# A change to a kernel

A Trainium2 kernel in raw Bass. Each change is traced through the code before it is run; then its result is given, and at the end why.

## The inputs

From the reference program:

~~~python
D_MODEL = 1024
BATCH = 1
SEQ = 512
DEPTH = 1
SB_HEADS = 8
SB_HEAD_DIM = 64
SB_WIDTH = SB_HEADS * SB_HEAD_DIM
Q_BLOCK = 128
CONV_WIDTH = D_MODEL // 2
CONV_K = 3
MEM_LEN = 256
MEM_HEADS = 4
MEM_HEAD_DIM = D_MODEL // MEM_HEADS
FFN_HIDDEN = -(-8 * D_MODEL // (3 * 256)) * 256
EPS = 1e-6
IN_SPLITS = (SB_WIDTH, SB_WIDTH, SB_WIDTH, CONV_WIDTH, CONV_WIDTH, CONV_WIDTH, D_MODEL, D_MODEL)
IN_WIDTH = sum(IN_SPLITS)
GRID_W = 64
CTX_LEN = 256
N_MIXERS = 2
N_MOD = 6
NORM_EPS = 1e-6
NA_HEADS = 16
NA_HEAD_DIM = D_MODEL // NA_HEADS
NA_WIN_H = 8
NA_WIN_W = 16
HY_FILTER_WIDTH = 64
HY_EMB_DIM = 33
HY_BANDS = (HY_EMB_DIM - 1) // 2
HY_SHORT_WIDTH = 3
HY_DECAY_TARGET = 1e-2
HY_SHORT_DECAY_PCT = 0.3
HY_LONG_DECAY_PCT = 1.5
D_FF = 2816
FFN_CONV_WIDTH = 3
_drawn_inputs = setup_inputs
def setup_inputs(seed=0):
    out = dict(first_inputs(seed))
    for name, value in second_inputs(seed + 1).items():
        if name != "x":
            out[name + "_2"] = value
    return out
def setup_inputs(seed=0):
    import zlib
    import numpy as np
    out = dict(_drawn_inputs(seed))
    spreads = {}
    factors = {'norm_mem_q': 8.0,
     'norm_mem_kv': 7.546,
     'l0_norm1_2': 8.0,
     'l0_na_q_gain_2': 8.0,
     'l0_na_k_gain_2': 8.0,
     'l0_na_rpb_2': 8.0,
     'l0_ffn_conv_b_2': 29.532,
     'l0_norm2_2': 7.713}
    for name, (base, spread) in spreads.items():
        noise = np.random.default_rng([zlib.crc32(name.encode()), seed]).standard_normal(out[name].shape)
        drawn = base * np.exp(spread * noise) if base else spread * noise
        out[name] = __import__('jax').numpy.asarray(drawn.astype(out[name].dtype))
    for name, factor in factors.items():
        out[name] = (out[name] * factor).astype(out[name].dtype)
    return out
~~~

## The kernel

This version passes the check below. Parts that the changes do not touch are left out, as marked.

~~~python
from contextlib import ExitStack
import numpy as np
import concourse.bass as bass
from concourse import mybir
F32 = mybir.dt.float32
F32R = mybir.dt.float32r
ACT = mybir.ActivationFunctionType
ALU = mybir.AluOpType
AX = mybir.AxisListType
P = 128
SEQ, MEM, CTX, D = 512, 256, 256, 1024
KT = D // P
TT = SEQ // P
SB_HEADS, SB_DIM = 8, 64
MEM_HEADS, MEM_DIM = 4, 256
# ... lines 16 to 24 left out
LAYERS = [("v", 2, 2048), ("qk", 4, 2048), ("gates", 8, 2048), ("conv_in", 4, 2048), ("conv_gate", 2, 2048),
# ... lines 26 to 28 left out
          ("na_qkv", 12, 2048), ("na_o", 4, 2048),
          ("nup0", FH, 2048), ("ndown0", KT, FH * P), ("nup1", FH, 2048), ("ndown1", KT, FH * P)]
# ... lines 31 to 35 left out
def layer_table():
    table, at = {}, 0
    for n, (name, units, size) in enumerate(LAYERS):
        after = LAYERS[n + 1][2] if n + 1 < len(LAYERS) else 0
        table[name] = (at, units, size, after)
        at += units
    return table
def over(eng, n, base, body):
    if n <= 4:
        for i in range(n):
            body(i, (base + i) % 2, i == n - 1)
        return
    m = (n - 1) // 2 * 2
    with eng.Fori(0, m, 2) as i:
        body(i, base % 2, False)
        body(i + 1, (base + 1) % 2, False)
    for i in range(m, n):
        body(i, (base + i) % 2, i == n - 1)
# ... lines 54 to 65 stand in the diff
    c = np.zeros((P, C_ALL), np.float32)
    r = np.arange(P)
    c[:, C_IDENT:C_IDENT + P] = np.eye(P)
    c[:, C_TRI:C_TRI + P] = np.where(r[:, None] >= r[None, :], -1.0, 0.0)
    c[:, C_ONES:C_ONES + P] = -1.0
# ... lines 71 to 82 left out
def program(nc, t, consts, out):
    tab = layer_table()
    n_units = sum(x[1] for x in tab.values())
    ctx = ExitStack()
    with ctx:
        base = 16512
        def place(name, off, shape, dt=F32):
            return nc.alloc_sbuf_tensor_at(name, shape, dt, offset=base + 4 * off)
        xT = place("xT", 0, [P, KT, SEQ])
        raw = [place(f"w_raw{s}", 4096 + 2048 * s, [P, 2048]) for s in range(2)]
        whi = [place(f"w_hi{s}", 8192 + 2048 * s, [P, 2048], F32R) for s in range(2)]
        wlo = [place(f"w_lo{s}", 12288 + 2048 * s, [P, 2048], F32R) for s in range(2)]
        h_hi = place("h_hi", 16384, [P, KT, SEQ], F32R)
        h_lo = place("h_lo", 20480, [P, KT, SEQ], F32R)
# ... lines 97 to 100 left out
        small = place("small", 25936, [P, 432])
        G = 26368
# ... lines 103 to 121 left out
        tb = [place("tb0", G + 9728, [P, 512]), place("tb1", G + 24064, [P, 512])]
# ... lines 123 to 189 left out
        modv = small[:, 72:136]
        gain1, gain2, gain1c = (small[:, x:x + 8] for x in (136, 144, 152))
# ... lines 192 to 222 left out
        bias = [place(f"bias{b}", off, [P, 4, 256]) for b, off in enumerate((4096 + 2048 * v_last, 5120 + 2048 * v_last, G + 2048))]
        mb_in = [place(f"mb_in{b}", G + 21760 + 384 * b, [P, 8, 48]) for b in range(2)]
        mb = [place(f"mb{b}", G + 22528 + 768 * b, [P, 3, 256]) for b in range(2)]
        qd = [place(f"qd{b}", G + 24576 + 1024 * b, [P, 2, SEQ], F32R) for b in range(2)]
        an_hi = place("an_hi", G + 0, [P, FH, SEQ], F32R)
        gs = place("gs", G + 5632, [P, 2, 516])
# ... lines 229 to 234 stand in the diff
        PITCH = 15 * 48
        TABLE = NA_HEADS * PITCH
        COPY = TABLE + 32
        rpb_scr = nc.dram_tensor("rpb_scr", (16 * COPY + 16,), F32)
        bias_scr = nc.dram_tensor("bias_scr", (GRID_H, 16, NA_HEADS, GRID_H * 48), F32).ap()
        masked_scr = nc.dram_tensor("masked_scr", (P, NA_HEADS, 3 * 256), F32).ap()
        ps = ctx.enter_context(nc.psum_tensor("ps", [P, 8, 512], F32))
        def bank(n, cols=512):
            return ps[:, n, 0:cols]
        def sem(name):
            return ctx.enter_context(nc.semaphore(name))
        w_dma = [sem(f"w_dma{s}") for s in range(2)]
        w_hi, w_lo, pe_done, evac = sem("w_hi"), sem("w_lo"), sem("pe_done"), sem("evac")
# ... lines 248 to 252 left out
        stat_ps, std_done, rstd_done, r_ps = sem("stat_ps"), sem("std_done"), sem("rstd_done"), sem("r_ps")
        ht, hhi, hlo = sem("ht"), sem("hhi"), sem("hlo")
# ... lines 255 to 260 left out
        z_ps, z_abs, z_exp, z_ln, sp_done, sp_hi, sp_lo = (sem(n) for n in (
            "z_ps", "z_abs", "z_exp", "z_ln", "sp_done", "sp_hi", "sp_lo"))
        tri_ps, wt_done, wt_hi, wt_lo, pv_ps, o_hi_done, o_lo_done = (sem(n) for n in (
            "tri_ps", "wt_done", "wt_hi", "wt_lo", "pv_ps", "o_hi_done", "o_lo_done"))
# ... lines 265 to 284 left out
        q_spill, q_spill_last, vc_ps, vo_done = sem("q_spill"), sem("q_spill_last"), sem("vc_ps"), sem("vo_done")
        qd_in = [sem(f"qd_in{b}") for b in range(2)]
        vt_in = [sem(f"vt_in{b}") for b in range(3)]
        mb_stored = [sem(f"mb_stored{b}") for b in range(2)]
        mb_built = sem("mb_built")
        bias_in = [sem(f"bias_in{b}") for b in range(3)]
# ... lines 291 to 296 stand in the diff
        def vm_bank(s):
            return bank(2 * s).rearrange("p (r n) -> p r n", r=2)
        sb_scores = ps[:, 4:7, :].rearrange("p b n -> p (b n)")[:, 0:1280]
        def v_banks(s):
            return ps[:, 2 * s:2 * s + 2, :].rearrange("p b (q n) -> p (b q) n", q=2)
        squares_of = dict(mix=sq_mix, mem_o=sq, down1=sq, na_o=sq)
        sums_of = dict(mix=sqacc_mix, mem_o=sqacc, down1=sqacc, na_o=sqacc)
# ... lines 304 to 325 left out
        def spill_values(eng, i, x):
# ... lines 327 to 329 left out
            for r in range(2):
                eng.dma_start(to[r], src[64 * r:64 * r + 64, 0:4, :].bitcast(F32)).then_inc(done, 16)
            eng.dma_start(v_scr[x, SEQ:, cols].rearrange("(q p) f -> p q f", p=P), src[:, 4:6, :].bitcast(F32)).then_inc(done, 16)
# ... lines 333 to 345 left out
        def vector_loads(eng):
            for rows, r0, name, n in VECTORS:
# ... lines 348 to 350 left out
                eng.dma_start(rows[r0:r0 + n, :], flat.rearrange("(r p) -> r p", p=P)).then_inc(vec_in, 16)
# ... lines 352 to 357 left out
        def _(sp):
# ... lines 359 to 368 left out
            def pair_layer(name, w, col0=0, after_first=None):
                b, n, _, _ = tab[name]
                def body(i, s, last):
                    dst = raw[s][:, :].rearrange("p (k n) -> p k n", n=256)
                    load(b + i, s, [(dst[:, 4 * g:4 * g + 4, :], w[:, 4 * g:4 * g + 4, at(i * 256 + col0, 256)])
                                    for g in range(2)])
                    if after_first and i == 0:
                        after_first()
                over(sp, n, b, body)
            def two_layer(name, w, col_a, col_b):
                b, n, _, _ = tab[name]
                def body(i, s, last):
                    dst = raw[s][:, :].rearrange("p (k n) -> p k n", n=256)
                    load(b + i, s, [(dst[:, :, 128 * g:128 * g + 128], w[:, :, at(i * 128 + c, 128)])
                                    for g, c in enumerate((col_a, col_b))])
                over(sp, n, b, body)
            def down_layer(name, w, k0):
                b, n, _, _ = tab[name]
                def body(i, s, last):
                    dst = raw[s][:, 0:FH * P].rearrange("p (k n) -> p k n", n=P)
                    load(b + i, s, [(dst[:, lo:hi, :], w[:, k0 + lo:k0 + hi, at(i * 128, 128)])
                                    for lo, hi in ((0, 6), (6, FH))])
# ... lines 391 to 500 left out
        def _(act):
# ... lines 502 to 504 left out
            def split_w(u, s, size):
                act.wait_ge(w_dma[s], 16 * u + (32 if s == 0 else 16))
                if not isinstance(u, int) or u >= 2:
                    act.wait_ge(pe_done, u - 1)
                act.activation(whi[s][:, 0:size], raw[s][:, 0:size], ACT.Copy).then_inc(w_hi, 1)
            def next_split(name, i, s, last):
                b, _, size, after = tab[name]
                if not last or after:
                    split_w(b + i + 1, 1 - s, after if last else size)
# ... lines 514 to 563 left out
            for i in range(n):
# ... lines 565 to 567 left out
                for m in range(2):
                    act.activation(qk_hi[:, 2 * i + m, :], bank(2 * s + m), ACT.Copy,
                                   scale=SB_DIM ** -0.5 if i < 2 else 1.0).then_inc(split_hi, 1)
# ... lines 571 to 631 left out
            def mod_multiply(name, i):
# ... lines 633 to 639 left out
                for k in range(KT):
                    last = act.activation(mod_tmp[:, k, :], mod_raw[c % 2][:, k, :], ACT.Copy,
                                          scale=silu_c[:, 8 * vec + k:8 * vec + k + 1])
                last.then_inc(mod_mul, 1)
            def squares(name, per, after=None, walk=over):
                b, n, _, _ = tab[name]
                sq = squares_of[name]
                def body(i, s, last):
                    next_split(name, i, s, last)
                    mod_multiply(name, i)
                    act.wait_ge(evac, b + i + 1)
                    for m in range(per):
                        act.activation(sq[:, at(m if per == 2 else s, 1), :], xT[:, at(i * per + m), :],
                                       ACT.Square).then_inc(x_sq, 1)
                    if after:
                        after(i)
                walk(act, n, b, body)
# ... lines 657 to 666 left out
            for i in range(n):
# ... lines 668 to 674 left out
                for m in range(2):
                    act.activation(km_hi[:, 2 * i + m, :], bank(2 * s + m, MEM), ACT.Copy).then_inc(split_hi, 1)
            def mem_v_high(u, head):
                act.wait_ge(pe_done, u + 1)
                act.activation(vm_hi[:, :, 256 * head:256 * head + 256], vm_bank(u % 2), ACT.Copy).then_inc(vm_hi_done, 1)
            def mem_q_high(i):
                u = tab["mem_q"][0] + i
                act.wait_ge(pe_done, u + 1)
                if i >= 2:
                    act.wait_ge(ms_ps, i - 1)
                for m in range(2):
                    act.activation(qm_hi[i % 2][:, m, :], bank(2 * (u % 2) + m), ACT.Copy,
                                   scale=MEM_DIM ** -0.5).then_inc(split_hi, 1)
# ... lines 688 to 693 left out
            def mem_prob_high(g):
                act.wait_ge(mp_ps, g + 1)
                act.activation(pt_hi[:, :, :], ps[:, 6:8, :], ACT.Copy).then_inc(mp_hi, 1)
            def mem_out(g):
                for m in range(2):
                    act.wait_ge(mo_ps, 2 * g + m + 1)
                    act.activation(h_hi[:, 2 * g + m, :], bank(6 + m), ACT.Copy).then_inc(mo_hi, 1)
# ... lines 701 to 737 left out
            def x_squares(i):
                for m in range(2):
                    act.activation(sq[:, m, :], xT[:, 2 * i + m, :], ACT.Square).then_inc(x_sq, 1)
            def x_gain_high(i):
                for k in (2 * i, 2 * i + 1):
                    act.activation(xg_hi[:, k, :], xT[:, k, :], ACT.Copy, scale=vcol(V_FFN + k)).then_inc(hhi, 1)
# ... lines 744 to 754 left out
            def up(name, count):
                b, n, _, _ = tab[name]
                def body(i, s, last):
                    mod_sum_high(name, i)
                    if count or i:
                        next_split(name, i, s, last)
                    mod_multiply(name, i)
                    act.wait_ge(gate_scaled, count + i + 1)
                    act.activation(sg[:, at(s), :], sg[:, at(s), :], ACT.Silu).then_inc(silu_done, 1)
                    act.wait_ge(af_done, count + i + 1)
                    act.activation(a_hi[:, at(i), :], af[:, at(s), :], ACT.Copy).then_inc(a_hi_done, 1)
                each(act, n, b, body)
# ... lines 767 to 769 left out
            for i in range(n):
                mod_sum_high("down0", i)
                next_split("down0", i, (b + i) % 2, i == n - 1)
# ... lines 773 to 776 left out
            for i in range(n):
                mod_sum_high("down1", i)
                next_split("down1", i, (b + i) % 2, i == n - 1)
                mod_multiply("down1", i)
                act.wait_ge(evac, b + i + 1)
                act.activation(sq[:, i % 2, :], xT[:, i, :], ACT.Square).then_inc(x_sq, 1)
                act.activation(sq_fin[:, i % 2, :], xT[:, i, :], ACT.Square, scale=vcol(V_FIN + i)).then_inc(x_sq, 1)
                if i == 5:
                    act.wait_ge(hc_t, KT)
                    act.activation(hc_hi[:, :, :], ctxT[:, :, :], ACT.Copy).then_inc(hc_h, 1)
            next_split("na_qkv", 0, tab["na_qkv"][0] % 2, False)
            act.wait_ge(eps_sq_done, 1)
            act.wait_ge(stat_ps, 3)
# ... lines 790 to 798 stand in the diff
            def na_exp(g):
                tau = g % 4
                act.wait_ge(ns_max, g + 1)
                if g >= 4:
                    act.wait_ge(np_ps, g - 3)
                act.activation(sc[:, tau, :], bank(score_bank(g)), ACT.Exp, bias=na_nmax[:, tau:tau + 1], scale=-1.0,
                               accum_out=na_den[:, tau:tau + 1]).then_inc(ns_exp, 1)
            def na_raw(head):
# ... lines 807 to 812 left out
                rows = slice(64 * half, 64 * half + 64)
                act.activation(q_raw[rows, a, :].rearrange("p (r t c) -> p t r c", t=4, c=16),
                               bank(6 + half)[0:64, :].rearrange("p (t r c) -> p t r c", t=4, r=8), ACT.Copy).then_inc(no_out, 1)
            def na_last_high(half):
                act.wait_ge(no_ps, NA_HEADS - 1 + half)
                rows, a = slice(64 * half, 64 * half + 64), KT - 1
                act.activation(q_hi[rows, a, :].rearrange("p (r t c) -> p t r c", t=4, c=16),
                               bank(6 + half)[0:64, :].rearrange("p (t r c) -> p t r c", t=4, r=8), ACT.Copy).then_inc(no_out, 1)
            def head_squares(i, job):
                act.wait_ge(evac, tab["na_qkv"][0] + i)
                x = slice(2 * job["j"], 2 * job["j"] + 2)
# ... lines 824 to 827 left out
            def head_squares_high(job):
# ... lines 829 to 831 left out
                act.activation(job["sq_hi"][:, :], job["sq"][:, :], ACT.Copy).then_inc(hn_sh, 1)
# ... lines 833 to 844 left out
            def head_factors(i, job):
# ... lines 846 to 855 left out
                act.activation(job["rs"][:, :], job["rs"][:, :], ACT.Exp, scale=-0.5).then_inc(hn_rd, 1)
            b, n, _, _ = tab["na_qkv"]
            for i in range(n):
# ... lines 859 to 871 left out
                if i >= 8:
# ... lines 873 to 888 left out
                    act.activation(to[:, 4:6, :], bank(4 + s).rearrange("p (q n) -> p q n", q=2), ACT.Copy).then_inc(vo_done, 1)
                    if i == n - 1:
                        next_split("na_qkv", i, s, True)
                    act.wait_ge(pe_done, b + i + 1)
                    act.activation(to[:, 0:4, :], v_banks(s), ACT.Copy).then_inc(vo_done, 1)
                if i == 9:
                    act.preload_act_table(ACT.Exp)
            for g in range(NA_G):
# ... lines 897 to 899 left out
                act.activation(np_hi[:, g % 2, :], bank(prob_bank(g)), ACT.Copy).then_inc(np_h, 1)
                if g % 4 == 1 and g > 4:
                    if g // 4 < NA_HEADS - 1:
                        na_raw(g // 4 - 1)
                    else:
# ... lines 905 to 926 stand in the diff
            up_conv("nup1", FH)
            b, n, _, _ = tab["ndown1"]
            over(act, n, b, lambda i, s, last: next_split("ndown1", i, s, last))
        @block.vector
        def _(dve):
            v = nc.vector
            def split_w(u, s, size):
                dve.wait_ge(w_hi, u + 1)
                v.tensor_tensor(wlo[s][:, 0:size], raw[s][:, 0:size], whi[s][:, 0:size].bitcast(F32),
                                ALU.subtract).then_inc(w_lo, 1)
            def next_split(name, i, s, last):
                b, _, size, after = tab[name]
                if not last or after:
                    split_w(b + i + 1, 1 - s, after if last else size)
            def low(out, full, high):
                return v.tensor_tensor(out, full, high.bitcast(F32), ALU.subtract)
            def norm_apply(n, gain, ks=range(KT)):
                def lo(k):
                    dve.wait_ge(hhi, KT * n + k + 1)
                    low(h_lo[:, k, :], (tb if n else tb_mix)[k % 2][:, :], h_hi[:, k, :]).then_inc(hlo, 1)
                for k in ks:
                    if k >= 2:
                        dve.wait_ge(hlo, KT * n + k - 1)
                    v.scalar_tensor_tensor((tb if n else tb_mix)[k % 2][:, :], xT[:, k, :], vcol(gain + k), bank(6),
                                           ALU.mult, ALU.mult).then_inc(ht, 1)
# ... lines 952 to 957 left out
            def norm_spread(n):
                dve.wait_ge(r_ps, n + 2)
            dve.wait_ge(vec_T, 1)
            v.tensor_copy(vecA[:, 0:8], bank(7)[:, 0:8]).then_inc(vec_sb, 1)
            def x_gain_lo(k):
                dve.wait_ge(xT_act, X_HIGH[k])
                v.scalar_tensor_tensor(xg_lo[:, k, :], bank(k), vcol(V_MIX + k), xg_hi[:, k, :].bitcast(F32),
                                       ALU.mult, ALU.subtract).then_inc(xT_dve, 1)
# ... lines 966 to 968 left out
            for j in range(2):
                w = slice(512 * j, 512 * j + 512)
                dve.wait_ge(split_hi, j + 1)
                low(wlo[0][:, w], raw[0][:, w], whi[0][:, w]).then_inc(xT_dve, 1)
                x_gain_lo(2 + j)
            dve.wait_ge(w_hi, 1)
            low(wlo[0][:, 1024:2048], raw[0][:, 1024:2048], whi[0][:, 1024:2048]).then_inc(w_lo, 1)
            for k in range(4, KT):
                x_gain_lo(k)
            for k in (2, 4, 6):
                v.tensor_copy(xT[:, k, :], bank(k)).then_inc(xT_dve, 1)
# ... lines 980 to 999 left out
            dve.wait_ge(r_ps, 1)
# ... lines 1001 to 1012 left out
            def sb_softplus(g):
                dve.wait_ge(z_ln, g + 1)
                v.scalar_tensor_tensor(sbT[:, :], sb_scores, 0.0, sbT[:, :], ALU.max, ALU.add).then_inc(sp_done, 1)
                if g:
                    dve.wait_ge(pv_ps, g)
                dve.wait_ge(sp_done, g + 1)
                v.tensor_copy(sb_hi[:, :], sbT[:, :]).then_inc(sp_hi, 1)
                dve.wait_ge(sp_hi, g + 1)
                low(sb_lo[:, :], sbT[:, :], sb_hi[:, :]).then_inc(sp_lo, 1)
# ... lines 1022 to 1024 left out
            for i in range(SB_HEADS):
                dve.wait_ge(wt_done, i + 1)
                v.tensor_copy(sb_hi[:, :], sbT[:, :]).then_inc(wt_hi, 1)
                dve.wait_ge(wt_hi, i + 1)
                low(sb_lo[:, :], sbT[:, :], sb_hi[:, :]).then_inc(wt_lo, 1)
                s = (b + i) % 2
                dve.wait_ge(pe_done, b + i + 1)
# ... lines 1032 to 1034 left out
                v.tensor_copy(sig[:, :, i, :], ps[:, 2 * s:2 * s + 2, :]).then_inc(evac, 1)
# ... lines 1036 to 1039 left out
                low(qk_lo[rows, i // 2, :], bank(7)[rows, :], qk_hi[rows, i // 2, :]).then_inc(o_lo_done, 1)
# ... lines 1041 to 1142 left out
            def update(name, per, norm=None, gate=None, after=None, walk=over):
                b, n, _, _ = tab[name]
                sq, sqacc = squares_of.get(name), sums_of.get(name)
                def body(i, s, last):
                    mod_sum_low(name, i)
                    next_split(name, i, s, last)
                    mod_sum(name, i)
                    dve.wait_ge(pe_done, b + i + 1)
                    for m in range(per):
                        x = xT[:, at(i * per + m), :]
                        y = ps[:, 2 * s + m:2 * s + m + 1, :]
                        if gate is None:
                            r = v.tensor_tensor(x, x, y, ALU.add)
                        else:
                            r = v.scalar_tensor_tensor(x, y, modv[:, at(i * per + (gate + m))], x, ALU.mult, ALU.add)
                    r.then_inc(evac, 1)
                    for m in range(0 if norm is None else per):
                        dve.wait_ge(x_sq, i * per + (KT * norm + m + 1))
                        dve.wait_ge(x_acc, i * per + ((KT + 1) * norm + m + 1))
                        v.tensor_tensor(sqacc[:, :], sqacc[:, :], sq[:, m if per == 2 else s, :], ALU.add).then_inc(x_acc, 1)
                    if after:
                        after(i)
                if norm is not None:
                    v.memset(sqacc[:, :], 0.0).then_inc(x_acc, 1)
                walk(dve, n, b, body)
# ... lines 1168 to 1223 left out
            def mem_prob_low(g):
                dve.wait_ge(mp_hi, g + 1)
                low(pt_lo[:, :, :], ps[:, 6:8, :], pt_hi[:, :, :]).then_inc(mp_lo, 1)
# ... lines 1227 to 1264 left out
            def x_sums(i):
                for m in range(2):
                    dve.wait_ge(x_sq, KT + 2 * i + m + 1)
                    dve.wait_ge(x_acc, KT + 1 + 2 * i + m + 1)
                    v.tensor_tensor(sqacc[:, :], sqacc[:, :], sq[:, m, :], ALU.add).then_inc(x_acc, 1)
            def x_gain_low(i):
                for k in (2 * i, 2 * i + 1):
                    dve.wait_ge(hhi, 2 * KT + k + 1)
                    v.scalar_tensor_tensor(xg_lo[:, k, :], xT[:, k, :], vcol(V_FFN + k), xg_hi[:, k, :].bitcast(F32),
                                           ALU.mult, ALU.subtract).then_inc(hlo, 1)
            v.memset(sqacc[:, :], 0.0).then_inc(x_acc, 1)
            for i in range(4):
                dve.wait_ge(pe_done, o0 + i + 1)
# ... lines 1278 to 1291 left out
            v.tensor_copy(r_ffn[:, :, :], ps[:, 6:7, :]).then_inc(r_ffn_done, 1)
            dve.wait_ge(r_ffn_done, 1)
            def up(name, count):
                b, n, _, _ = tab[name]
                def body(i, s, last):
                    mod_sum_low(name, i)
                    if count or i:
                        next_split(name, i, s, last)
                    mod_sum(name, i)
                    dve.wait_ge(pe_done, b + i + 1)
                    v.tensor_tensor(sg[:, at(s), :], ps[:, 2 * s:2 * s + 1, :], r_ffn[:, :, :], ALU.mult).then_inc(gate_scaled, 1)
                    v.tensor_tensor(af[:, at(s), :], ps[:, 2 * s + 1:2 * s + 2, :], r_ffn[:, :, :], ALU.mult).then_inc(up_scaled, 1)
                    dve.wait_ge(up_scaled, count + i + 1)
                    dve.wait_ge(silu_done, count + i + 1)
                    v.tensor_tensor(af[:, at(s), :], af[:, at(s), :], sg[:, at(s), :], ALU.mult).then_inc(af_done, 1)
                    dve.wait_ge(a_hi_done, count + i + 1)
                    low(a_lo[:, at(i), :], af[:, at(s), :], a_hi[:, at(i), :]).then_inc(evac, 1)
# ... lines 1309 to 1318 left out
            for i in range(n):
                mod_sum_low("down1", i)
                next_split("down1", i, (b + i) % 2, i == n - 1)
# ... lines 1322 to 1326 left out
                if i == 6:
                    dve.wait_ge(hc_h, 1)
                    low(hc_lo[:, :, :], ctxT[:, :, :], hc_hi[:, :, :]).then_inc(hc_l, 1)
                dve.wait_ge(pe_done, b + i + 1)
                v.tensor_tensor(xT[:, i, :], xT[:, i, :], bank(2 * ((b + i) % 2)), ALU.add).then_inc(evac, 1)
                for m, (total, part) in enumerate(((sqacc, sq), (sqacc_fin, sq_fin))):
                    dve.wait_ge(x_sq, 2 * KT + 2 * i + m + 1)
                    dve.wait_ge(x_acc, 2 * (KT + 1) + 2 * i + m + 2)
                    v.tensor_tensor(total[:, :], total[:, :], part[:, i % 2, :], ALU.add).then_inc(x_acc, 1)
            next_split("na_qkv", 0, tab["na_qkv"][0] % 2, False)
            dve.wait_ge(std_done, 3)
            v.reciprocal(rstd, std).then_inc(rstd_done, 1)
            dve.wait_ge(std_done, 4)
            v.reciprocal(rstd0[:, 0:4], std0[:, 0:4]).then_inc(rstd_done, 1)
            norm_spread(2)
            def norm_apply_shifted(n, gain, shift, tb):
                def lo(k):
                    dve.wait_ge(hhi, KT * n + k + 1)
                    v.scalar_tensor_tensor(h_lo[:, k, :], tb[k % 2][:, :], modv[:, shift + k:shift + k + 1],
                                           h_hi[:, k, :].bitcast(F32), ALU.add, ALU.subtract).then_inc(hlo, 1)
                for k in range(KT):
                    if k >= 2:
                        dve.wait_ge(hlo, KT * n + k - 1)
                    v.scalar_tensor_tensor(tb[k % 2][:, :], xT[:, k, :], gain[:, k:k + 1], bank(6),
                                           ALU.mult, ALU.mult).then_inc(ht, 1)
                    if k:
                        lo(k - 1)
                lo(KT - 1)
            norm_apply_shifted(3, gain1, 0, tb3)
            def na_den_step(g):
                dve.wait_ge(ns_exp, g + 1)
                v.reciprocal(na_rden[:, g % 4:g % 4 + 1], na_den[:, g % 4:g % 4 + 1]).then_inc(ns_rden, 1)
            def na_last_low(half):
                dve.wait_ge(no_out, NA_HEADS - 1 + half)
                rows, a = slice(64 * half, 64 * half + 64), KT - 1
                v.tensor_tensor(q_lo[rows, a, :].rearrange("p (r t c) -> p t r c", t=4, c=16),
                                bank(6 + half)[0:64, :].rearrange("p (t r c) -> p t r c", t=4, r=8),
                                q_hi[rows, a, :].bitcast(F32).rearrange("p (r t c) -> p t r c", t=4, c=16),
                                ALU.subtract).then_inc(no_last_lo, 1)
            def na_max(g):
# ... lines 1367 to 1374 left out
                v.tensor_tensor_reduce(out=o, in0=o, in1=bias[head % 3][:, kind:4:3 - kind, :], scale=1.0, scalar=3.0e38,
                                       op0=ALU.add, op1=ALU.min, accum_out=na_nmax[:, tau:tau + 1]).then_inc(ns_max, 1)
# ... lines 1377 to 1387 left out
            def head_squares_low(job):
                dve.wait_ge(hn_sh, job["n"] + 1)
                low(job["sq_lo"][:, :], job["sq"][:, :], job["sq_hi"][:, :]).then_inc(hn_sl, 1)
# ... lines 1391 to 1404 left out
            for i in range(n):
# ... lines 1406 to 1419 left out
                if i in (9, 10):
                    dve.wait_ge(r_ps, 5)
                    for k in range(4 * i - 36, 4 * i - 32):
                        v.scalar_tensor_tensor(xT[:, k, :], xT[:, k, :], vcol(V_FIN + k), bank(7), ALU.mult, ALU.mult).then_inc(xfin, 1)
# ... lines 1424 to 1429 left out
                if i >= 8:
# ... lines 1431 to 1437 left out
                    if i == n - 1:
                        next_split("na_qkv", i, s, True)
                if i >= 8:
                    dve.wait_ge(vo_done, 2 * (i - 8) + 2)
                else:
                    dve.wait_ge(pe_done, b + i + 1)
                x_banks = ps[:, 2 * s:2 * s + 2, :]
                c_bank = bank(4 + s).rearrange("p (a n) -> p a n", a=2)
                j = 2 * (i % 4)
                if i >= 8:
                    low(to[0][:, 0:4, :], v_banks(s), to[1][:, 0:4, :]).then_inc(evac, 1)
# ... lines 1449 to 1457 left out
            for g in range(NA_G):
                if 1 < g + 1 < NA_G:
                    na_den_step(g + 1)
                if g + 3 < NA_G:
                    na_max(g + 3)
                dve.wait_ge(np_h, g + 1)
                low(np_lo[:, g % 2, :], bank(prob_bank(g)), np_hi[:, g % 2, :]).then_inc(np_l, 1)
                if g == NA_G - 3:
# ... lines 1466 to 1486 stand in the diff
                        dve.wait_ge(gc_step, 3 * i + (3 * count + tap))
# ... lines 1488 to 1497 stand in the diff
            update("ndown1", 1, gate=40)
            for n in range(2 * TT):
                dve.wait_ge(out_T, n + 1)
                v.tensor_copy(out_rows[:, n // 2, 512 * (n % 2):512 * (n % 2) + 512], bank(n)).then_inc(out_sb, 1)
        @block.tensor
        def _(pe):
            mm = nc.tensor.matmul
            def product(o, w_h, w_l, x_h, x_l, first, last, **kw):
                mm(o, w_h, x_h, start=first, stop=False, **kw)
                mm(o, w_h, x_l, start=False, stop=False, **kw)
                return mm(o, w_l, x_h, start=False, stop=last, **kw)
            def unit(u):
                pe.wait_ge(w_lo, u + 1)
                if not isinstance(u, int) or u >= 2:
                    pe.wait_ge(evac, u - 1)
            def pair_unit(u, s, x_h, x_l, cols=SEQ, arrive=None):
                unit(u)
                for k in range(KT):
                    if arrive:
                        arrive(k)
                    for m in range(2):
                        w = slice(256 * k + 128 * m, 256 * k + 128 * m + 128)
                        last = product(bank(2 * s + m, cols), whi[s][:, w], wlo[s][:, w], x_h[:, k, :], x_l[:, k, :],
                                       k == 0, k == KT - 1)
                last.then_inc(pe_done, 1)
            def pair_layer(name, x_h, x_l, cols=SEQ, arrive=None):
                b, n, _, _ = tab[name]
                if arrive:
                    pair_unit(b, b % 2, x_h, x_l, cols, arrive)
                    if n <= 4:
                        for i in range(1, n):
                            pair_unit(b + i, (b + i) % 2, x_h, x_l, cols)
                    else:
                        over(pe, n - 1, b + 1, lambda i, s, last: pair_unit(b + 1 + i, s, x_h, x_l, cols))
                else:
                    over(pe, n, b, lambda i, s, last: pair_unit(b + i, s, x_h, x_l, cols))
            def down_layer(name, source, a_hi):
                b, n, _, _ = tab[name]
                def body(i, s, last, follow=False):
                    unit(b + i)
                    for k in range(FH):
                        if follow:
                            pe.wait_ge(evac, tab[source][0] + k + 1)
                        w = slice(128 * k, 128 * k + 128)
                        r = product(bank(2 * s), whi[s][:, w], wlo[s][:, w], a_hi[:, k, :], a_lo[:, k, :],
                                    k == 0, k == FH - 1)
                    r.then_inc(pe_done, 1)
                body(0, b % 2, False, follow=True)
                over(pe, n - 1, b + 1, lambda i, s, last: body(i + 1, s, last))
            def norm_stats(n, acc):
                pe.wait_ge(x_acc, acc)
                for q in range(TT):
                    last = mm(bank(7)[:, q:q + 1], (sqacc if n else sqacc_mix)[:, q * P:q * P + P], one, start=True, stop=True)
                last.then_inc(stat_ps, 1)
            def norm_spread(n):
                pe.wait_ge(rstd_done, n + 1)
                for q in range(TT):
                    last = nc.tensor.transpose(bank(6)[:, q * P:q * P + P], rstd[:, q:q + 1].to_broadcast([P, P]), ident)
                last.then_inc(r_ps, 1)
            def mod_totals(name, i):
# ... lines 1558 to 1565 left out
                mm(o, r_ones, mod_low[j % 2][:, :], start=False, stop=True).then_inc(mod_ps, 1)
# ... lines 1567 to 1575 left out
            for i in range(n):
# ... lines 1577 to 1583 left out
                for k in range(KT):
# ... lines 1585 to 1588 left out
                    if i == 1 and k == 4:
# ... lines 1590 to 1592 left out
                        last.then_inc(r_ps, 1)
# ... lines 1594 to 1597 left out
                last.then_inc(pe_done, 1)
# ... lines 1599 to 1605 left out
            pair_unit(b, b % 2, h_hi, h_lo, arrive=lambda k: pe.wait_ge(hlo, k + 1))
# ... lines 1607 to 1850 left out
            def na_scores(g):
# ... lines 1852 to 1864 left out
                mm(o, qd[head % 2][:, 1, P * tau:P * tau + P], keys, start=False, stop=True).then_inc(ns_ps, 1)
# ... lines 1866 to 1890 left out
            for i in range(n):
# ... lines 1892 to 1895 left out
                for k in range(KT):
                    if i == 0:
                        pe.wait_ge(hlo, 3 * KT + k + 1)
# ... lines 1899 to 1901 left out
                    for m in range(2 if i < 8 else 0):
                        w = slice(256 * k + 128 * m, 256 * k + 128 * m + 128)
                        last = product(bank(2 * s + m), whi[s][:, w], wlo[s][:, w], h_hi[:, k, :], h_lo[:, k, :],
# ... lines 1905 to 1912 left out
                    if i == 9 and k == 2:
# ... lines 1914 to 1916 left out
                        r.then_inc(r_ps, 1)
# ... lines 1918 to 1921 left out
                last.then_inc(pe_done, 1)
            for g in range(NA_G):
                na_transpose(g)
                if g == 0:
                    pe.wait_ge(evac, b + n)
                    na_scores(3)
                if g + 4 < NA_G:
                    na_scores(g + 4)
                if g:
# ... lines 1931 to 1939 stand in the diff
            pe.wait_ge(evac, n_units)
            for n in range(TT):
                for k in range(KT):
                    last = nc.tensor.transpose(bank(2 * n + k // 4)[:, (k % 4) * P:(k % 4) * P + P],
                                               xT[:, k, n * P:n * P + P], ident)
                    if k % 4 == 3:
                        last.then_inc(out_T, 1)
        @block.gpsimd
        def _(pool):
# ... lines 1949 to 1956 left out
            with pool.Fori(0, 16, 1) as c:
                pool.dma_start(scr[at(c * (COPY + 1), TABLE)].rearrange("(p n) -> p n", p=120),
# ... lines 1959 to 1967 left out
            pool.wait_ge(hlo, KT)
# ... lines 1969 to 1997 left out
            def normalise(g):
                pool.wait_ge(ns_rden, g + 1)
                pool.tensor_tensor(sc[:, g % 4, :], sc[:, g % 4, :], na_rden[:, g % 4:g % 4 + 1].to_broadcast([P, 512]),
                                   ALU.mult).then_inc(ns_norm, 1)
# ... lines 2002 to 2004 left out
            def output_low(a):
                pool.wait_ge(no_hi, a + 1)
                pool.tensor_tensor(q_lo[:, a, :], q_raw[:, a, :], q_hi[:, a, :].bitcast(F32), ALU.subtract).then_inc(no_lo, 1)
# ... lines 2008 to 2011 left out
            for head in range(2):
                pool.memset(bias[head][:, 3, :], 0.0).then_inc(mb_built, 1)
            pool.wait_ge(vc_ps, 4)
            pool.memset(bias[2][:, 3, :], 0.0).then_inc(mb_built, 1)
# ... lines 2016 to 2041 left out
~~~

## The check

Each version is built for the chip and then run in the instruction-level simulator with its race detector on. The run must end, and the outputs must be finite and agree with the reference within bounds. A version can fail by a data race, a semaphore race, a deadlock, NaN or inf, wrong values, a read of memory that it has not written, or a refusal by the build. The simulator fills memory that was never written with NaN and refuses most reads of bytes that still belong to an earlier tile.

## Change 1, to the kernel above

~~~diff
--- before.py
+++ after.py
@@ -54,12 +54,13 @@
 def each(eng, n, base, body):
     for i in range(n):
         body(i, (base + i) % 2, i == n - 1)
-def first_apart(eng, n, base, body, split_done):
+def first_two_apart(eng, n, base, body, split_done):
     if not split_done:
         over(eng, n, base, body)
         return
-    body(0, base % 2, False, split=False)
-    over(eng, n - 1, base + 1, lambda i, s, last: body(i + 1, s, last))
+    body(0, base % 2, False, split=False, raw_unit=True)
+    body(1, (base + 1) % 2, False, split=False)
+    over(eng, n - 2, base + 2, lambda i, s, last: body(i + 2, s, last))
 def at(x, n=1):
     return bass.ds(x, n)
 def constants():
@@ -229,6 +230,10 @@
         gl = place("gl", G + 6664, [P, 2, SEQ])
         gc = place("gc", G + 7688, [P, 2, SEQ])
         gf = place("gf", G + 8712, [P, 2, SEQ])
+        sh = place("sh", 25936 + 296, [P, KT, 2], F32R)
+        ws = small[:, 320:322]
+        r_nup = place("r_nup", G + 12288, [P, SEQ])
+        rg = place("rg", G + 12800, [P, 2, SEQ])
         out_rows = place("out_rows", G + 16384, [P, TT, D])
         v_scr = nc.dram_tensor("v_scr", (2, 6 * P, D), F32).ap()
         q_scr = nc.dram_tensor("q_scr", (2, D, SEQ), F32).ap()
@@ -291,6 +296,9 @@
         ns_ps, ns_max, ns_exp, ns_rden, ns_norm = (sem(n) for n in ("ns_ps", "ns_max", "ns_exp", "ns_rden", "ns_norm"))
         np_ps, np_h, np_l, no_ps, no_out, no_hi, no_lo, no_last_lo = (sem(n) for n in (
             "np_ps", "np_h", "np_l", "no_ps", "no_out", "no_hi", "no_lo", "no_last_lo"))
+        AFTER_SB = SB_HEADS
+        sh_hi, sh_done, xg2_hi, xg2_lo, raw_used = z_exp, z_ln, sp_done, sp_hi, z_abs
+        ws_ps, ws_done, r_nup_done, rg_done = tri_ps, wt_done, wt_hi, pv_ps
         gs_zero, gs_done, gc_step, gl_done, gf_done, ga_hi = (sem(n) for n in (
             "gs_zero", "gs_done", "gc_step", "gl_done", "gf_done", "ga_hi"))
         out_T, out_sb, out_dma = sem("out_T"), sem("out_sb"), sem("out_dma")
@@ -790,9 +798,11 @@
             act.activation(std, bank(7)[:, 0:4], ACT.Sqrt, bias=eps_sq, scale=1.0 / D).then_inc(std_done, 1)
             act.wait_ge(stat_ps, 4)
             act.activation(std0[:, 0:4], bank(2 * ((tab["na_qkv"][0] + 1) % 2))[:, 0:4], ACT.Sqrt, bias=eps, scale=1.0 / D).then_inc(std_done, 1)
-            def high_parts_shifted(n, shift, tb):
+            def high_parts_shifted(n, shift, tb, free=None):
                 for k in range(KT):
                     act.wait_ge(ht, KT * (n - 1) + k + 1)
+                    if free:
+                        free(k)
                     act.activation(h_hi[:, k, :], tb[k % 2][:, :], ACT.Identity,
                                    bias=modv[:, shift + k:shift + k + 1]).then_inc(hhi, 1)
             high_parts_shifted(3, 0, tb3)
@@ -905,22 +915,34 @@
                         na_last_high(0)
             na_last_high(1)
             act.preload_act_table(ACT.Sqrt)
-            squares("na_o", 2)
+            act.activation(sh[:, :, 0], modv[:, 24:32], ACT.Copy).then_inc(sh_hi, 1)
+            def x_gain2_high(i):
+                for k in (2 * i, 2 * i + 1):
+                    act.activation(h_hi[:, k, :], xT[:, k, :], ACT.Copy, scale=gain2[:, k:k + 1]).then_inc(xg2_hi, 1)
+            squares("na_o", 2, after=x_gain2_high)
             next_split("nup0", 0, tab["nup0"][0] % 2, False)
             norm_std(4)
-            high_parts_shifted(4, 24, tb)
+            act.wait_ge(r_ps, 6)
+            act.activation(r_nup[:, :], bank(6), ACT.Copy).then_inc(r_nup_done, 1)
+            high_parts_shifted(4, 24, tb, free=lambda k: act.wait_ge(*((raw_used, AFTER_SB + k + 1) if k < KT - 1 else (pe_done, tab["nup0"][0] + 1))))
             def up_conv(name, count):
                 b, n, _, _ = tab[name]
-                def body(i, s, last, split=True):
+                def body(i, s, last, split=True, raw_unit=False):
                     if split:
                         next_split(name, i, s, last)
-                    act.wait_ge(pe_done, b + i + 1)
-                    act.activation(gs[:, at(s), 1:1 + SEQ], ps[:, 2 * s + 1:2 * s + 2, :], ACT.Copy).then_inc(gs_done, 1)
+                    if raw_unit:
+                        split_w(b + 2, b % 2, 2048)
+                        act.wait_ge(ws_done, AFTER_SB + 1)
+                        act.wait_ge(rg_done, AFTER_SB + 1)
+                        act.activation(gs[:, at(s), 1:1 + SEQ], rg[:, 1:2, :], ACT.Identity, bias=ws[:, 1:2]).then_inc(gs_done, 1)
+                    else:
+                        act.wait_ge(pe_done, b + i + 1)
+                        act.activation(gs[:, at(s), 1:1 + SEQ], ps[:, 2 * s + 1:2 * s + 2, :], ACT.Copy).then_inc(gs_done, 1)
                     act.wait_ge(gc_step, 3 * i + (3 * count + 3))
                     act.activation(gl[:, at(s), :], gc[:, at(s), :], ACT.Gelu, bias=vecA[:, at(i + (V_CB + count))]).then_inc(gl_done, 1)
                     act.wait_ge(gf_done, i + (count + 1))
                     act.activation(an_hi[:, at(i), :], gf[:, at(s), :], ACT.Copy).then_inc(ga_hi, 1)
-                first_apart(act, n, b, body, not count)
+                first_two_apart(act, n, b, body, not count)
             up_conv("nup0", 0)
             b, n, _, _ = tab["ndown0"]
             over(act, n, b, lambda i, s, last: next_split("ndown0", i, s, last))
@@ -1466,21 +1488,36 @@
                     na_last_low(0)
             na_last_low(1)
             dve.wait_ge(xfin, KT)
-            update("na_o", 2, 4, gate=16)
-            next_split("nup0", 0, tab["nup0"][0] % 2, False)
+            dve.wait_ge(sh_hi, AFTER_SB + 1)
+            low(sh[:, :, 1], modv[:, 24:32], sh[:, :, 0]).then_inc(sh_done, 1)
+            def x_gain2_low(i):
+                for k in (2 * i, 2 * i + 1):
+                    dve.wait_ge(xg2_hi, AFTER_SB + k + 1)
+                    v.scalar_tensor_tensor(h_lo[:, k, :], xT[:, k, :], gain2[:, k:k + 1], h_hi[:, k, :].bitcast(F32),
+                                           ALU.mult, ALU.subtract).then_inc(xg2_lo, 1)
+            update("na_o", 2, 4, gate=16, after=x_gain2_low)
             v.memset(gs[:, :, 0:1], 0.0).then_inc(gs_zero, 1)
             v.memset(gs[:, :, SEQ + 1:SEQ + 2], 0.0).then_inc(gs_zero, 1)
             norm_rstd(4)
+            next_split("nup0", 0, tab["nup0"][0] % 2, False)
             norm_spread(4)
             norm_apply_shifted(4, gain2, 24, tb)
+            dve.wait_ge(ws_ps, AFTER_SB + 1)
+            v.tensor_reduce(ws, bank(4)[:, 0:4].rearrange("p (m n) -> p m n", m=2), AX.X, ALU.add).then_inc(ws_done, 1)
             dve.wait_ge(gs_zero, 2)
             def up_conv(name, count):
                 b, n, _, _ = tab[name]
-                def body(i, s, last, split=True):
+                def body(i, s, last, split=True, raw_unit=False):
                     if split:
                         next_split(name, i, s, last)
                     g = gs[:, at(s), :]
                     c = gc[:, at(s), :]
+                    if raw_unit:
+                        split_w(b + 2, b % 2, 2048)
+                        dve.wait_ge(r_nup_done, AFTER_SB + 1)
+                        dve.wait_ge(pe_done, b + 1)
+                        v.tensor_tensor(rg[:, 1, :], bank(2 * s + 1), r_nup[:, :], ALU.mult).then_inc(rg_done, 1)
+                        v.tensor_tensor(rg[:, 0, :], bank(2 * s), r_nup[:, :], ALU.mult).then_inc(rg_done, 1)
                     dve.wait_ge(gs_done, i + (count + 1))
                     v.tensor_scalar(c, g[:, :, 0:SEQ], vecB[:, at(i + (V_CW + count))], None, ALU.mult).then_inc(gc_step, 1)
                     for tap in (1, 2):
@@ -1488,10 +1525,15 @@
                         v.scalar_tensor_tensor(c, g[:, :, tap:tap + SEQ], vecB[:, at(i + (V_CW + count + FT * tap))], c,
                                                ALU.mult, ALU.add).then_inc(gc_step, 1)
                     dve.wait_ge(gl_done, i + (count + 1))
-                    v.tensor_tensor(gf[:, at(s), :], ps[:, 2 * s:2 * s + 1, :], gl[:, at(s), :], ALU.mult).then_inc(gf_done, 1)
+                    if raw_unit:
+                        dve.wait_ge(ws_done, AFTER_SB + 1)
+                        dve.wait_ge(rg_done, AFTER_SB + 2)
+                        v.scalar_tensor_tensor(gf[:, s, :], rg[:, 0, :], ws[:, 0:1], gl[:, s, :], ALU.add, ALU.mult).then_inc(gf_done, 1)
+                    else:
+                        v.tensor_tensor(gf[:, at(s), :], ps[:, 2 * s:2 * s + 1, :], gl[:, at(s), :], ALU.mult).then_inc(gf_done, 1)
                     dve.wait_ge(ga_hi, i + (count + 1))
                     low(a_lo[:, at(i), :], gf[:, at(s), :], an_hi[:, at(i), :]).then_inc(evac, 1)
-                first_apart(dve, n, b, body, not count)
+                first_two_apart(dve, n, b, body, not count)
             up_conv("nup0", 0)
             update("ndown0", 1, gate=40)
             up_conv("nup1", FH)
@@ -1931,9 +1973,32 @@
                     na_values(g - 1)
             na_values(NA_G - 1)
             pair_layer("na_o", q_hi, q_lo, arrive=lambda k: pe.wait_ge(*((no_lo, k + 1) if k < KT - 1 else (no_last_lo, 2))))
-            norm_stats(4, 45)
-            norm_spread(4)
-            pair_layer("nup0", h_hi, h_lo, arrive=lambda k: pe.wait_ge(hlo, 4 * KT + k + 1))
+            b, n, _, _ = tab["nup0"]
+            s = b % 2
+            unit(b)
+            pe.wait_ge(sh_done, AFTER_SB + 1)
+            for k in range(KT):
+                pe.wait_ge(xg2_lo, AFTER_SB + k + 1)
+                if k == KT - 1:
+                    for m in range(2):
+                        for j in range(KT):
+                            w = slice(256 * j + 128 * m, 256 * j + 128 * m + 128)
+                            for x in (whi[s], wlo[s]):
+                                last = mm(bank(4)[:, 2 * m:2 * m + 2], x[:, w], sh[:, j, :], start=m == 0 and j == 0 and x is whi[s],
+                                          stop=m == 1 and j == KT - 1 and x is wlo[s], skip_group_check=True)
+                    last.then_inc(ws_ps, 1)
+                for m in range(2):
+                    w = slice(256 * k + 128 * m, 256 * k + 128 * m + 128)
+                    last = product(bank(2 * s + m), whi[s][:, w], wlo[s][:, w], h_hi[:, k, :], h_lo[:, k, :], k == 0, k == KT - 1)
+                if k < KT - 1:
+                    last.then_inc(raw_used, 1)
+                if k == 3:
+                    norm_stats(4, 45)
+                if k == 5:
+                    norm_spread(4)
+            last.then_inc(pe_done, 1)
+            pair_unit(b + 1, (b + 1) % 2, h_hi, h_lo, arrive=lambda k: pe.wait_ge(hlo, 4 * KT + k + 1))
+            over(pe, n - 2, b + 2, lambda i, s, last: pair_unit(b + 2 + i, s, h_hi, h_lo))
             down_layer("ndown0", "nup0", an_hi)
             pair_layer("nup1", h_hi, h_lo)
             down_layer("ndown1", "nup1", an_hi)
~~~

### Trace

1. The diff, in order.
- `first_two_apart` replaces `first_apart`: bodies 0 and 1 are peeled and `over` runs n-2 trips.
- New places: `sh` (F32R, [P,8,2], at small+296), `ws` (small 320:322), `r_nup` (G+12288), `rg` (G+12800).
- Nine stickbreaking semaphores get second names with offset `AFTER_SB = 8`.
- `high_parts_shifted` gains `free`.
- ACT: writes `sh` column 0, writes raw products into `h_hi` during `na_o`, copies bank 6 to `r_nup`, and gets the `raw_unit` branch.
- DVE: writes `sh` column 1, writes `h_lo` during `na_o`, moves `next_split` behind `norm_rstd`, reduces bank 4 to `ws`, and gets the `raw_unit` branch with `rg`.
- PE: unit b of `nup0` runs on unnormalised x, with stats in bank 7, the spread in bank 6 and the shift product in bank 4.

2. Loop cover. `an_hi` spans G+0 to `gs` at G+5632, so FH = 5632/512 = 11. `over` with n = 9 gives m = 8, Fori trips 0,2,4,6 and then i = 8, which is body 10 with last true. Slots start at (b+2)%2 = b%2. Is every weight unit split once? Unit b comes from the last `na_o` split and b+1 from `next_split("nup0", 0, ...)`. Unit b+2 comes from `split_w(b + 2, b % 2, 2048)`, body 1 splits none, and body 2 splits b+3. Both engines do the same, so the counts close.

3. Can the early split deadlock? ACT's `split_w(b+2)` waits `pe_done >= b+1`, which is the end of raw unit b. PE unit b waits `w_lo >= b+1` and `evac >= b-1`, neither of which needs body 0. PE unit b+1 then needs `w_lo >= b+2`, `evac >= b` and `hlo`, all supplied before DVE enters `up_conv`. DVE's split of b+2 waits for ACT's split, and ACT enters body 0 after `high_parts_shifted`. No cycle appears.

4. Raw inputs. For k = 0, ACT writes `h_hi[:,0,:]` after its `evac` wait and raises `xg2_hi` to 9. DVE waits for 9, writes `h_lo` and raises `xg2_lo` to 9, and PE waits for 9. For k = 7 the values are 16. The `xT` block was updated before that `evac` increment. Prior tenants of `h_hi`/`h_lo` during attention cannot be listed in full, because many placement lines are left out.

5. Is `h_hi` overwritten while PE reads the raw version? `free` waits `raw_used >= 9+k` for k = 0..6 and `pe_done >= b+1` for k = 7. PE increments `raw_used` on the last product of each k from 0 to 6 and `pe_done` on that of k = 7. DVE overwrites `h_lo[k]` only after `hhi`, which follows that wait. These accesses are ordered.

6. Reused semaphores. `wt_hi` rises once in each of eight visible DVE trips, and `sp_done` and `sp_hi` once per `sb_softplus(g)`. Their final values fit 8. The matching increments of `z_abs`, `z_exp`, `tri_ps` and `pv_ps` are left out. The printed `z_ln`, `wt_done` and `pv_ps` waits use one count per head. Within the new use, `rg_done` rises to 9 after gate row 1 and to 10 after row 0. ACT's wait for 9 therefore covers `rg[:, 1:2, :]`, and DVE's wait for 10 covers row 0.

7. The shift product. `sh[:, :, 0]` is written by ACT and `sh[:, :, 1]` by DVE after `sh_hi >= 9`. PE waits `sh_done >= 9`. Each m uses two columns of bank 4, with 16 matmuls over j and over whi/wlo. Only the first has `start`. The Trainium skill's PSUM page says this clears the bits of the whole bank, so the m = 1 columns are overwritten first and then accumulated. Opening only once is right here. The reduction over n adds hi and lo and gives `ws` [P,2]. DVE reads it after `ws_ps >= 9`.

8. Does the algebra hold? The usual h is x·gain2·r + shift. Unit b gives W^T(x·gain2) in banks 2s and 2s+1, `rg` multiplies by r per token, and `ws` adds W^T·shift per output row. Gate half m = 1 uses `ws[:,1:2]` and value half m = 0 uses `ws[:,0:1]`. The values agree.

9. Statistics inside unit b. PE waits `x_acc >= 45` after k = 3, and DVE reaches that in `update("na_o")` without unit b. ACT's `norm_std(4)` and DVE's `norm_rstd(4)` precede the spread after k = 5. DVE's moved split of b+1 waits only for ACT's earlier split. Banks 6 and 7 were released by `no_last_lo >= 2`, which PE waited for in `na_o`. No deadlock arises here.

10. Bank 6 now has two readers. ACT issues `act.wait_ge(r_ps, 6)` and then `act.activation(r_nup[:, :], bank(6), ACT.Copy)`. DVE's `norm_spread(4)` is `dve.wait_ge(r_ps, 6)`, after which `norm_apply_shifted(4, gain2, 24, tb)` starts at k = 0 with `bank(6)` as an input. Does anything put one after the other? The k = 0 product waits for no ACT increment beyond `r_ps`, and `hhi` is waited for only later, in `lo(0)`. DVE first waits `r_nup_done` in `up_conv`, far after these reads. In the other direction ACT waits for `ht` only after its copy. The pair is unordered on all 128 partitions of one bank.

11. Does the split of b+1 separate them in time? It merely precedes DVE's own wait. PE posts `r_ps` from k = 5, after both engines have served the stats. If the split has finished, both engines are released by the same increment. If not, the copy may finish first, but nothing enforces it. The Trainium skill's PSUM page states that ScalarE and VectorE reading one bank and quadrant together is a collision, reads against reads included, and returns wrong data. The printed high/low reads of one bank, such as `mem_prob_low` after `mp_hi`, are ordered by a wait, whereas this pair is not.

12. Remaining accesses. `gs` in raw body 0 comes from `rg` and `ws`, both waited for. The value and gate banks of unit b are both read by DVE before its `evac`. Bank 4 is written again only in the output transposes, after `evac >= n_units`. `tb0` at G+9728 meets the last eight words of `gf` (8712+1024 = 9736), but the ACT reads of `tb0` are confirmed by `hhi` before DVE writes `gf`. Earlier tenants of `r_nup` and `rg` are in left-out lines.

13. Weighing. Splits, counts, the raw overwrite and the algebra close. The one printed fault is the bank 6 pair in step 10, with both reads released by `r_ps = 6`. Both only read, so it counts only where a bank conflict between two readers is reported. If it is not reported, the version should pass. The forecast is a PSUM bank conflict, with considerable doubt.

Verdict before the run: it fails with a data race (chance of passing: 46 in 100).

### Result

The version failed with a data race.

~~~text
PsumBankConflict: PSUM bank conflict (core 0): Activation READ(ps) and the earlier DVE READ(ps) both use PSUM bank 6, partitions 0-31, and nothing orders them: the earlier instruction is DVE instruction #1107 and engine Activation is only synchronized with DVE instructions through #1104.
Prior Instruction I-5005 : DVE TensorScalarPtr out=[dt.float32@tb1_64_set:[[512, 128], [1, 512]]] in=[dt.float32@xT_49_set+512:[[4096, 128], [1, 512]], dt.float32@small_62_set+145:[[432, 128], [1, 1]], dt.float32@ps_set+3072:[[4096, 128], [1, 512]]] op0=AluOpType.mult reverse0=False op1=AluOpType.mult reverse1=False apply_transpose=False is_tensor_scalar_addr=False is_scalar_tensor_tensor=True is_tensor_tensor_scan=False negate_second_output=False  update:S[ht]++1
Current Instruction I-2618 : ACT Activation wait:S[r_ps]>=6 out=[dt.float32@r_nup_174_set:[[512, 128], [1, 512]]] in=[dt.float32@ps_set+3072:[[4096, 128], [1, 512]], 0, 1, 0] func=ActivationFunctionType.Copy  update:S[wt_hi]++1
~~~

## Trying a fix

Step 10 found this fault. Offset `ps_set+3072` is bank 6; DVE #1107, with `xT` +512 and `small` +145, is the k = 1 product, and I-2618 is the `r_nup` copy. DVE must wait for `r_nup_done` before its first product; otherwise ACT would wait on `ht`, which opens too early.

~~~diff
--- before.py
+++ after.py
@@ -1502,4 +1502,5 @@
             next_split("nup0", 0, tab["nup0"][0] % 2, False)
             norm_spread(4)
+            dve.wait_ge(r_nup_done, AFTER_SB + 1)
             norm_apply_shifted(4, gain2, 24, tb)
             dve.wait_ge(ws_ps, AFTER_SB + 1)
~~~

The ninth count comes from the ACT copy itself, so all eight DVE reads of bank 6 follow it. The copy needs only `r_ps` at 6 and earlier ACT work, so no cycle forms. The eight earlier counts of `wt_hi` are printed. What remains is a later fault the stop may have hidden: the left-out counts of `z_abs` and `tri_ps`, or earlier tenants of `rg`. These look likely sound. Chance of passing: 86 in 100.

The patched version passed the check.

The pass confirms that ordering the two readers of bank 6 is enough, and that no later fault was hidden from this check; the patched version was not run on a chip. The patch cures the fault: the reads are now ordered, and no check is touched. The later `r_nup_done` wait in the `raw_unit` branch is now redundant. The try's "must" was too strong. `ht` opens too early at ACT's printed count of 25, which only the k = 0 product has to reach, but a wait for `ht` at 26 before the copy would cover the k = 0 and k = 1 products. DVE issues both before `lo(0)`, and its k = 2 product waits for `hlo`, which needs an `hhi` that ACT raises only after the copy. That place to mend would also order the reads; it was not run.

## Why change 1 failed

The deciding rule is in the Trainium skill's PSUM page: two engines on one bank and quadrant collide, reads against reads included. Before the change ACT read only `tb` here, so DVE alone read the bank after the spread.

On a chip, if the reads overlap, that page reports error 1004 and mostly wrong read data, so the chip is exposed too (not run).

The trace in hindsight. The forecast was right. Step 10 decided it and holds. It argued from the k = 0 product; the message names k = 1, which is also issued before `lo(0)` first waits on `hhi`.

The doubt in step 13, whether two readers are reported, is settled by the message. Steps 4, 6 and 12 rested partly on left-out placements or increments. The patched version keeps those placements and reused semaphores and passes, which settles them for the checker only.

To carry over. When a change adds a copy of a PSUM bank on one engine, check that every other engine's access to that bank and quadrant is ordered before or after the copy. Two reads need an order as well, and one semaphore value that releases both gives none.
